# A change to a kernel

A Trainium2 kernel in Tile. Each change is traced through the code before it is run; then its result is given, and at the end why.

## The inputs

From the reference program:

~~~python
D_MODEL = 2048
BATCH = 1
SEQ = 512
DEPTH = 1
DEC_BATCH = 8
DEC_SEQ = 1
PAST_LEN = 2048
PAGE_SIZE = 128
N_META = 16
HG_WIDTH = D_MODEL // 2
AT_WIDTH = D_MODEL - HG_WIDTH
HG_DK = 128
HG_DV = 128
HG_HEADS = HG_WIDTH // HG_DV
HG_KW = HG_HEADS * HG_DK
AT_DQK = 64
AT_DV = 2 * AT_DQK
AT_HEADS = AT_WIDTH // AT_DV
AT_QKW = AT_HEADS * 2 * AT_DQK
N_BUCKETS = 32
MAX_DISTANCE = 128
MAX_EXACT = N_BUCKETS // 2
CHUNK = 64
Q_BLOCK = 128
RMS_EPS = 1e-6
NEG_INF = -1e30
PROJ_WIDTHS = [HG_KW, HG_KW, HG_WIDTH, HG_WIDTH, AT_QKW, AT_QKW, AT_WIDTH, AT_WIDTH]
D_IN = sum(PROJ_WIDTHS)
SPLIT_OFFSETS = [int(v) for v in np.cumsum(PROJ_WIDTHS)[:-1]]
kernel_name = "hymba_hgrn2_diffattn_decode_step"
_drawn_inputs = setup_inputs
def setup_inputs(seed: int = 0) -> dict:
    key = jax.random.key(seed)
    ks = jax.random.split(key, 16)
    n_pages = PAST_LEN // PAGE_SIZE
    n_phys = (5 * DEC_BATCH * n_pages + 3) // 4
    perm = jax.random.permutation(ks[5], n_phys)[:DEC_BATCH * n_pages]
    page_table = perm.reshape(DEC_BATCH, n_pages).astype(jnp.int32)
    f32 = jnp.float32
    return {
        "x_prompt": jax.random.normal(ks[0], (BATCH, SEQ, D_MODEL), f32),
        "x_sample": jax.random.normal(ks[1], (DEC_BATCH, DEC_SEQ, D_MODEL), f32),
        "cache_k": jax.random.normal(ks[2], (DEPTH, n_phys, PAGE_SIZE, AT_HEADS, 2 * AT_DQK), f32),
        "cache_v": jax.random.normal(ks[3], (DEPTH, n_phys, PAGE_SIZE, AT_HEADS, AT_DV), f32),
        "state_hgrn": 0.3 * jax.random.normal(ks[4], (DEPTH, DEC_BATCH, HG_HEADS, HG_DK, HG_DV), f32),
        "page_table": page_table,
        "meta_tokens": jax.random.normal(ks[6], (N_META, D_MODEL), f32),
        "rel_bias": 0.1 * jax.random.normal(ks[7], (N_BUCKETS, AT_HEADS), f32),
        "hgrn_lb": 0.1 * jax.random.normal(ks[8], (DEPTH + 1, HG_KW), f32),
        "norm_g": 1.0 + 0.02 * jax.random.normal(ks[9], (DEPTH, D_MODEL), f32),
        "w_in": jax.random.normal(ks[10], (DEPTH, D_MODEL, D_IN), f32) * D_MODEL ** -0.5,
        "hgrn_norm_g": 1.0 + 0.02 * jax.random.normal(ks[11], (DEPTH, HG_DV), f32),
        "diff_norm_g": 1.0 + 0.02 * jax.random.normal(ks[12], (DEPTH, AT_DV), f32),
        "diff_lambda": 0.1 * jax.random.normal(ks[13], (DEPTH, 4, AT_DQK), f32),
        "w_out": jax.random.normal(ks[14], (DEPTH, D_MODEL, D_MODEL), f32) * D_MODEL ** -0.5,
        "final_norm_g": 1.0 + 0.02 * jax.random.normal(ks[15], (D_MODEL,), f32),
    }
def setup_inputs(seed=0):
    import zlib
    import numpy as np
    out = dict(_drawn_inputs(seed))
    spreads = {}
    factors = {'rel_bias': 2.863,
     'hgrn_norm_g': 6.319,
     'diff_norm_g': 8.0,
     'diff_lambda': 8.0,
     'final_norm_g': 2.722}
    for name, (base, spread) in spreads.items():
        noise = np.random.default_rng([zlib.crc32(name.encode()), seed]).standard_normal(out[name].shape)
        drawn = base * np.exp(spread * noise) if base else spread * noise
        out[name] = __import__('jax').numpy.asarray(drawn.astype(out[name].dtype))
    for name, factor in factors.items():
        out[name] = (out[name] * factor).astype(out[name].dtype)
    return out
~~~

## The kernel

This version passes the check below. Parts that the changes do not touch are left out, as marked.

~~~python
import math
from contextlib import ExitStack
import numpy as np
import concourse.bass as bass
import concourse.tile as tile
from concourse import mybir
from concourse._compat import with_exitstack
F32 = mybir.dt.float32
F32R = mybir.dt.float32r
U32 = mybir.dt.uint32
I32 = mybir.dt.int32
AF = mybir.ActivationFunctionType
ALU = mybir.AluOpType
AX = mybir.AxisListType
P = 128
D = 2048
KC = D // P
SEQ = 512
NS = 8
NM = 16
CK = NM + SEQ + NS
CQ = SEQ + NS
S0 = SEQ
K0 = NM + SEQ
NKEY = NM + SEQ
H = 8
NPG = 16
NPHYS = 160
CHUNK = 64
EPS = 1e-6
NEG = -1e30
LAM_INIT = 0.8 - 0.6 * math.exp(-0.3 * 0)
W = 656
def rel_bucket(n):
    n = np.maximum(n, 0)
    nl = np.maximum(n, 16).astype(np.float32)
    large = 16 + (np.log(nl / np.float32(16)) / np.float32(math.log(128 / 16)) * np.float32(16)).astype(np.int32)
    return np.where(n < 16, n, np.minimum(large, 31))
def shape_constants():
# ... lines 40 to 43 left out
    scan[:, 0] = 0.0
    scan[:, NM:K0:CHUNK] = 0.0
    scan[:, K0:] = 0.0
    cst = np.concatenate([ident, pair, scan], axis=1)
    x = np.arange(W)
    dist = 400 - np.where(x < 528, x, x - W)
    strip = np.where(dist >= 0, rel_bucket(dist), 32)
    far = np.full(P, rel_bucket(np.array(129)))
    near = rel_bucket(P - np.arange(P))
    new = np.zeros(P, np.int64)
    cols = np.concatenate([strip, far, near, new])
    oh = (np.arange(33)[:, None] == cols[None, :]).astype(np.float32)
    return cst, oh
OF = W
NOH = W + 3 * P
class Counted:
    def __init__(self, eng, clock, name):
        self.eng, self.clock, self.name = eng, clock, name
# ... lines 62 to 80 left out
def ap_dtype(ap):
    return ap.dtype
@with_exitstack
def layer_kernel(ctx: ExitStack, tc: tile.TileContext, A):
    nc = tc.nc
    PSUM = bass.MemoryType.PSUM
    cp = ctx.enter_context(tc.tile_pool(name="const", bufs=1))
    big = ctx.enter_context(tc.tile_pool(name="big", bufs=1))
    wp = ctx.enter_context(tc.tile_pool(name="wp", bufs=2))
    mp = ctx.enter_context(tc.tile_pool(name="mp", bufs=1))
    sm = ctx.enter_context(tc.tile_pool(name="sm", bufs=2))
    psd = ctx.enter_context(tc.tile_pool(name="psd", bufs=3, space=PSUM))
    pst = ctx.enter_context(tc.tile_pool(name="pst", bufs=2, space=PSUM))
    pss = ctx.enter_context(tc.tile_pool(name="pss", bufs=2, space=PSUM))
    psv = ctx.enter_context(tc.tile_pool(name="psv", bufs=1, space=PSUM))
    dr = ctx.enter_context(tc.tile_pool(name="dr", bufs=1, space=bass.MemoryType.DRAM))
    clock = {"pe": 0.0, "dve": 0.0, "act": 0.0, "dma": 0.0}
    V, G, T = Counted(nc.vector, clock, "dve"), nc.gpsimd, Counted(nc.tensor, clock, "pe")
    load, store = nc.sync.dma_start, nc.scalar.dma_start
    class Act(Counted):
        def __getattr__(self, op):
            return getattr(self.eng, op) if op == "preload_act_table_set" else Counted.__getattr__(self, op)
    S = Act(nc.scalar, clock, "act")
    EXPLN = "natural_log_exp_and_others"
    S.preload_act_table_set(EXPLN)
    def tp(name):
        return pst.tile([P, 512], F32, name=name, tag="tp")
    def sc(name):
        return pss.tile([P, 512], F32, name=name, tag="sc")
    pre = ctx.enter_context(ExitStack())
    hw = pre.enter_context(tc.tile_pool(name="pre", bufs=1))
    ident = cp.tile([P, P], F32, name="ident")
# ... lines 113 to 115 left out
    def load_x(j):
        xs[j] = hw.tile([P, D], F32, name=f"x{j}", tag=f"L{j % 4}")
        load(out=xs[j], in_=A["x_prompt"][0, j * P:(j + 1) * P, :])
    grow = hw.tile([1, D], F32, name="grow", tag="grow")
    store(out=grow, in_=A["norm_g"])
    rowg = hw.tile([KC, P], F32, name="rowg", tag="rowg")
    store(out=rowg, in_=A["norm_g"][0].rearrange("(k p) -> k p", p=P))
    xs4 = hw.tile([NM + NS, D], F32, name="x4", tag="L3")
# ... lines 124 to 128 left out
    ones = cp.tile([P, P], F32, name="ones")
    G.memset(ones, 1.0)
    eps = cp.tile([P, 1], F32, name="eps")
    G.memset(eps, EPS)
    gB = hw.tile([P, D], F32, name="gB", tag="gB")
    warm = psv.tile([P, 512], F32, name="warm", tag="pv")
    def keep_warm(n):
        for _ in range(n):
            T.matmul(warm[:, :P], ones, ones, start=True, stop=True)
    GK = 4
    NPB = 6
    NG = KC // GK
    RATE = 3.0
    LEAD = 3
    def win(o):
        return A["w_in"][0, :, o * P:(o + 1) * P]
    HQ, HF, HI, HG, AQ, AK, AV, AG = (8 * i for i in range(8))
    blocks = []
    MID = NM + SEQ // 2
    hq_, hk_ = ((NM, MID), (MID, CK)), ((0, MID), (MID, CK))
    for h in range(H):
        blocks.append((f"aq{h}", win(AQ + h), hq_))
    for h in range(H):
        blocks.append((f"ak{h}", win(AK + h), hk_))
    for h in range(H):
        blocks.append((f"av{h}", win(AV + h), hk_))
    for h in range(H):
        hi_, hf_ = (f"hi{h}", win(HI + h), hk_), (f"hf{h}", win(HF + h), hk_)
        blocks += [hf_, hi_] if h == 0 else [hi_, hf_]
        blocks.append((f"hq{h}", win(HQ + h), hq_))
    for h in range(H):
        blocks.append((f"hg{h}", win(HG + h), hq_))
    for h in range(H):
        blocks.append((f"ag{h}", win(AG + h), hq_))
    NIN = len(blocks)
    LASTP = ((0, 256), (256, 384), (384, CQ))
    for n in range(KC):
        blocks.append((f"o{n}", A["w_out"][0, :, n * P:(n + 1) * P], ((0, 256), (256, CQ)) if n < KC - 1 else LASTP))
    NB = len(blocks)
    raws, parts, psums = {}, {}, {}
    def arrival(mb):
        clock["dma"] = max(clock["dma"], clock["pe"], clock["dve"]) + mb * RATE
        return clock["dma"] + 2.0
    def load_raw(i):
        b, z = divmod(i, 2)
        if b < NB:
            raws[i] = wp.tile([P, KC // 2, P], F32, name="raw", tag="raw", bufs=3)
            arrival(0.5)
            (store if i > 2 else load)(out=raws[i], in_=blocks[b][1][z * D // 2:(z + 1) * D // 2, :].rearrange("(k p) n -> p k n", p=P))
    def split(u):
# ... lines 179 to 183 left out
        hi = wp.tile([P, GK, P], F32R, name="hi", tag="hi", bufs=4)
        lo = wp.tile([P, GK, P], F32R, name="lo", tag="lo", bufs=4)
        S.copy(hi, raw)
        (V if lo_on_dve(b, g) else G).tensor_tensor(lo, raw, hi.bitcast(F32), op=ALU.subtract)
        parts[u] = (hi, lo)
        if z == 0 and i:
            load_raw(i + 2)
    def lo_on_dve(b, g):
        return b == 1 or (0 < b < 8 and g % 2 == 0) or (b >= NIN and g == 1)
    def group(u, mh, ml, only=None):
# ... lines 194 to 196 left out
        if b not in psums:
            psums[b] = [psd.tile([P, c1 - c0], F32, name="ps", tag="ps") for c0, c1 in halves]
        hi, lo = parts[u] if keep else parts.pop(u)
        for z, ((c0, c1), ps) in enumerate(zip(halves, psums[b])):
            if only not in (None, z):
                continue
            for kk in range(GK):
                k = g * GK + kk
                T.matmul(ps, hi[:, kk, :], mh[g][:, kk, c0:c1], start=k == 0, stop=False)
                T.matmul(ps, hi[:, kk, :], ml[g][:, kk, c0:c1], start=False, stop=False)
            for kk in range(GK):
                k = g * GK + kk
                T.matmul(ps, lo[:, kk, :], mh[g][:, kk, c0:c1], start=False, stop=k == KC - 1)
    load_raw(0)
    xh = [big.tile([P, GK, CK], F32R, name=f"xh{g}", tag=f"xh{g}") for g in range(NG)]
    xl = [big.tile([P, GK, CK], F32R, name=f"xl{g}", tag=f"xl{g}") for g in range(NG)]
    junk = mp.tile([P, D], mybir.dt.bfloat16, name="junk", tag="aq")
    turn = [0]
    stats = {}
    def norm_stat(j):
        n = xn[j]
        ss = stats[j] = sm.tile([P, 1], F32, name="ss", bufs=5)
        S.activation(junk[:n], xs[j][:n], AF.Square, accum_out=ss[:n])
        S.activation(ss[:n], ss[:n], AF.Ln, scale=1.0 / D, bias=eps[:n])
        S.activation(ss[:n], ss[:n], AF.Exp, scale=-0.5)
    def norm_scale(j, q):
        cs = slice(q * 512, (q + 1) * 512)
        V.scalar_tensor_tensor(xs[j][:, cs], xs[j][:, cs], stats[j], gB[:, cs], op0=ALU.mult, op1=ALU.mult)
    def to_columns(j, g):
        turn[0] += 1
        t = (tp if turn[0] % 2 else sc)("t_x")
        for kk in range(GK):
            T.transpose(t[:, kk * P:(kk + 1) * P], xs[j][:, (g * GK + kk) * P:(g * GK + kk + 1) * P], ident)
        t3 = t.rearrange("p (k c) -> p k c", c=P)
        cs = slice(NM + j * P, NM + (j + 1) * P)
        S.copy(xh[g][:, :, cs], t3)
        V.tensor_tensor(xl[g][:, :, cs], t3, xh[g][:, :, cs].bitcast(F32), op=ALU.subtract)
    load_x(2)
    load_raw(1)
# ... lines 236 to 240 left out
    for q in range(4):
        t = (tp if q % 2 else sc)("t_g")
        T.matmul(t, ones[0:1, :], grow[:, q * 512:(q + 1) * 512], start=True, stop=True)
        gb.append(t)
    tg = psd.tile([P, 512], F32, name="t_gx", tag="ps")
    T.transpose(tg[:, 0:KC], rowg, ident[:KC, :KC])
    gx = hw.tile([P, KC], F32, name="gx", tag="gx")
# ... lines 248 to 250 left out
    t = psd.tile([P, 512], F32, name="t_xs", tag="ps")
# ... lines 252 to 260 left out
    x24 = hw.tile([P, KC, 24], F32, name="x24", tag="x24")
# ... lines 262 to 264 left out
    def small_columns(g):
        for c0, c1, s0, s1 in ((0, NM, 0, NM), (K0, CK, NM, NM + NS)):
            xv = x24[:, g * GK:(g + 1) * GK, s0:s1]
            G.tensor_copy(xh[g][:, :, c0:c1], xv)
            G.tensor_tensor(xl[g][:, :, c0:c1], xv, xh[g][:, :, c0:c1].bitcast(F32), op=ALU.subtract)
# ... lines 270 to 304 left out
    rows = hw.tile([18, P], F32, name="rows", tag="rows")
# ... lines 306 to 308 left out
    oh = hw.tile([33, NOH], F32, name="oh", tag="oh")
    store(out=oh, in_=A["oh"])
    relb = hw.tile([33, H], F32, name="relb", tag="relb")
    V.memset(relb[32:33, :], NEG)
    store(out=relb[0:32, :], in_=A["rel_bias"])
    dl = hw.tile([P, 256], F32, name="dl", tag="dl")
    store(out=dl, in_=A["diff_lambda"].rearrange("a b c -> a (b c)").to_broadcast([P, 256]))
    ptab = cp.tile([1, P], I32, name="ptab")
    store(out=ptab, in_=A["page_table"].rearrange("(o s) p -> o (s p)", o=1))
    cst = cp.tile([P, P + CK], F32, name="cst")
# ... lines 319 to 321 left out
    dp = hw.tile([P, 2, 64], F32, name="dp", tag="dp")
    dlv = dl.rearrange("p (a b c) -> p a b c", a=2, b=2)
    nlam = cp.tile([P, 1], F32, name="nlam")
    lb = cp.tile([P, H], F32, name="lb")
    lb1 = cp.tile([P, H], F32, name="lb1")
    bm = cp.tile([P, 3, H], F32, name="bm")
    bdec = cp.tile([P, NPG, 2 * H], F32, name="bdec")
    b_far, b_near, b_new = bm[:, 0, :], bm[:, 1, :], bm[:, 2, :]
    rowd = dr.tile([H, W], F32, name="rowd")
    skew = dr.tile([H, P * W], F32, name="skew")
    gat = cp.tile([P, 1], F32, name="gat")
    cols = cp.tile([P, 18], F32, name="cols")
    ghg = cols[:, 16:17]
    def small_constants():
        t = tp("t_rows")
        T.transpose(t[:, :18], rows, ident[:18, :18])
        V.tensor_copy(cols, t[:, :18])
        V.tensor_scalar(gat, cols[:, 17:18], 1.0 - LAM_INIT, None, op0=ALU.mult)
        V.tensor_tensor(dp, dlv[:, :, 0, :], dlv[:, :, 1, :], op=ALU.mult)
        dsum = sm.tile([P, 2], F32, name="dsum", bufs=1)
        V.tensor_reduce(dsum, dp, axis=AX.X, op=ALU.add)
        lbm = sm.tile([P, H], F32, name="lbm", bufs=1)
        lbe = sm.tile([P, 2, H], F32, name="lbe", bufs=1)
        lbr = cols[:, 0:16].rearrange("p (r h) -> p r h", r=2)
        V.tensor_tensor(lbm, lbr[:, 0, :], lbr[:, 1, :], op=ALU.max)
        V.tensor_tensor(lbe, lbr, lbm.unsqueeze(1).to_broadcast([P, 2, H]), op=ALU.subtract)
# ... lines 348 to 350 left out
        brow = hw.tile([H, W], F32, name="brow", tag="brow")
        for c0, c1 in ((0, 512), (512, W)):
            t = tp("t_br")
            T.matmul(t[:H, :c1 - c0], relb, oh[:, c0:c1], start=True, stop=True)
            V.tensor_scalar(brow[:, c0:c1], t[:H, :c1 - c0], -1.0, None, op0=ALU.mult)
        yield
# ... lines 357 to 360 left out
        V.tensor_tensor(lb, lbe[:, 0, :], lbm, op=ALU.mult)
        V.tensor_scalar(lb1, lb, -1.0, 1.0, op0=ALU.mult, op1=ALU.add)
        yield
        store(out=rowd, in_=brow)
        t = tp("t_bm")
        for i in range(3):
            T.matmul(t[:, i * H:(i + 1) * H], oh[:, OF + i * P:OF + (i + 1) * P], relb, start=True, stop=True)
        V.tensor_copy(bm.rearrange("p m h -> p (m h)"), t[:, :3 * H])
        for c in range(2):
            bv = bdec.rearrange("p g (h c) -> p g h c", c=2)[:, :, :, c]
            V.tensor_copy(bv[:, 0:NPG - 1, :], b_far.unsqueeze(1).to_broadcast([P, NPG - 1, H]))
            V.tensor_copy(bv[:, NPG - 1, :], b_near)
        for h in range(H):
            yield
            store(out=skew[h].rearrange("(p w) -> p w", w=W), in_=rowd[h:h + 1, :].to_broadcast([P, W]))
        flag("const")
    for g in range(NG):
        group(g, xh, xl, 1)
        split(NG + g)
    aq = mp.tile([P, H, CQ], F32, name="aq")
    ak = [None] * H
    hgm = [None] * H
    akS = cp.tile([P, NS, H], F32, name="akS")
    avS = cp.tile([P, NS, H], F32, name="avS")
    oSa = cp.tile([P, NS, H], F32, name="oSa")
    oSh = cp.tile([P, H, NS], F32, name="oSh")
    wnew = cp.tile([P, NS, H], F32, name="wnew")
    snew = cp.tile([P, NS, H, 2], F32, name="snew")
    gSh = cp.tile([P, H, NS], F32, name="gSh")
    gSa = cp.tile([P, H, NS], F32, name="gSa")
    amask = [cp.tile([P, P], F32, name=f"am{i}") for i in range(2)]
    for a in amask:
        G.memset(a, 0.0)
    slot = [0]
    flags = {}
    threads = []
    pages = []
    def flag(name):
        flags[name] = slot[0]
    def spawn(gen, *after, first=False):
        threads.insert(0 if first else len(threads), [gen, list(after), 0])
    def step_threads():
        ran = False
        for th in list(threads):
            if th[2] > slot[0] or any(flags.get(f, slot[0]) >= slot[0] for f in th[1]):
                continue
            ran = True
            try:
                w = next(th[0])
                th[2] = slot[0] + (w if isinstance(w, int) else 1)
                th[1] = [] if w is None or isinstance(w, int) else [w] if isinstance(w, str) else list(w)
            except StopIteration:
                threads.remove(th)
        return ran
    UNIT, BEHIND, SOON = 1.8, 2.4, 0.0
    def fill():
        while clock["dve"] + UNIT < clock["pe"] and (done[0] >= len(ready) or ready[done[0]] < clock["pe"] + SOON) and page_step():
            pass
        clock["dve"] = max(clock["dve"], clock["pe"] - BEHIND)
    def later(slots, **k):
        def gen():
            yield slots
            store(**k)
        spawn(gen())
    qd = dr.tile([NS, H * P], F32, name="qd")
    hvd = [dr.tile([NS, P], F32, name=f"hvd{h}") for h in range(H)]
# ... lines 427 to 429 left out
    AHEAD = NPB - 1
    KA = 3
# ... lines 432 to 441 left out
    def load_pages(upto):
        while len(loaded) < min(upto, len(steps)):
            kind, s, g = steps[len(loaded)]
            i = s * NPG + g
            t = pg.tile([P, H * P], F32, name="pgt", tag="pg", bufs=NPB)
            r = nc.sync.value_load(ptab[0:1, i:i + 1], min_val=0, max_val=NPHYS - 1)
            load(out=t, in_=(ck if kind == "k" else cv)[bass.ds(r, 1), :, :].rearrange("o t c -> (o t) c"))
            loaded.append(t)
            ready.append(arrival(0.5))
    half = [0]
    qready = {}
    def load_q(s):
        if s < NS:
            qbs[s] = pg.tile([P, H * P], F32, name="qb", tag="acc" if s == 1 else "qb")
            qready[s] = arrival(0.5)
            load(out=qbs[s], in_=qd[s:s + 1, :].to_broadcast([P, H * P]))
    def page_step():
# ... lines 459 to 461 left out
        kind, s, g = steps[i]
        z = half[0]
        if z == 0:
            if kind == "k" and (flags.get("q", slot[0]) >= slot[0] or g == 0 and s >= KA and f"w{s - KA}" not in flags):
# ... lines 466 to 469 left out
            if g == 0 and kind == "k":
                scs[s] = sm.tile([P, NPG + 1, 2 * H], F32, name="scd", bufs=KA)
            elif g == 0:
                accs[s] = pg.tile([P, H, P], F32, name="acc", tag="acc")
# ... lines 474 to 480 left out
        else:
            acc, w = accs[s], ws[s]
            vt = pt.rearrange("p (h d) -> p h d", d=P)
            for h in range(z * H // 2, (z + 1) * H // 2):
                if g == 0:
                    V.tensor_scalar(acc[:, h, :], vt[:, h, :], w[:, g, h:h + 1], None, op0=ALU.mult)
                else:
                    V.scalar_tensor_tensor(acc[:, h, :], vt[:, h, :], w[:, g, h:h + 1], acc[:, h, :], op0=ALU.mult, op1=ALU.add)
        half[0] = 1 - z
        if z:
            if g == NPG - 1:
# ... lines 492 to 498 left out
            load_pages(i + 1 + AHEAD)
        return True
    def softmax_dec(s):
        sco = scs[s]
        scp = sco[:, 0:NPG, :]
        V.tensor_tensor(scp, scp, bdec, op=ALU.add)
        V.tensor_copy(sco[:, NPG, :], snew[:, s].rearrange("p h c -> p (h c)"))
        mx = sm.tile([P, 2 * H], F32, name="mx", bufs=1)
        V.tensor_reduce(mx, sco.rearrange("p g a -> p a g"), axis=AX.X, op=ALU.max)
        yield 2
        t = tp("t_mx")
        T.transpose(t[:2 * H, :P], mx, ident)
        m16 = sm.tile([2 * H, 1], F32, name="m16", bufs=1)
        V.tensor_reduce(m16, t[:2 * H, :P], axis=AX.X, op=ALU.max)
        yield 2
        t2 = tp("t_mb")
        T.matmul(t2[:, :2 * H], m16.to_broadcast([2 * H, P]), ident[:2 * H, :2 * H], start=True, stop=True)
        V.tensor_tensor(sco, sco, t2[:, :2 * H].unsqueeze(1).to_broadcast([P, NPG + 1, 2 * H]), op=ALU.subtract)
        S.activation(sco, sco, AF.Exp)
        yield 2
        rs = sm.tile([P, 2 * H], F32, name="rs", bufs=1)
        V.tensor_reduce(rs, scp.rearrange("p g a -> p a g"), axis=AX.X, op=ALU.add)
        yield 2
        t3 = tp("t_sum")
        T.matmul(t3[:, :2 * H], ones, rs, start=True, stop=True)
        cf = sm.tile([P, 2 * H], F32, name="cf", bufs=1)
        V.tensor_tensor(cf, t3[:, :2 * H], sco[:, NPG, :], op=ALU.add)
        V.reciprocal(cf, cf)
        c1 = cf.rearrange("p (h c) -> p h c", c=2)[:, :, 1]
        V.tensor_scalar(c1, c1, nlam, None, op0=ALU.mult)
        V.tensor_tensor(sco, sco, cf.unsqueeze(1).to_broadcast([P, NPG + 1, 2 * H]), op=ALU.mult)
        w = sm.tile([P, NPG, H], F32, name="wd", bufs=KA)
# ... lines 531 to 535 left out
    def pv_end(s):
        yield
        t = tp("t_o")
        for h in range(H):
            T.matmul(t[:, h:h + 1], accs[s][:, h, :], ones[:, 0:1], start=True, stop=True)
        S.copy(oSa[:, s, :], t[:, 0:H])
        flag(f"pv{s}")
    def decode_q():
        for b in range(2):
            qs = hw.tile([NS, 512], F32, name="qs", tag="t3", bufs=2)
            t = tp("t_q")
            for h in range(4):
                T.transpose(t[:NS, h * P:(h + 1) * P], aq[:, b * 4 + h, S0:S0 + NS], ident)
            S.activation(qs, t[:NS, :], AF.Copy, scale=-1.0)
            store(out=qd[:, b * 512:(b + 1) * 512], in_=qs)
# ... lines 551 to 555 left out
    def decode_snew():
        pr = sm.tile([P, NS, H], F32, name="pr", bufs=1)
        V.tensor_tensor(pr, aq[:, :, S0:S0 + NS].rearrange("p h s -> p s h"), akS, op=ALU.mult)
        yield
        for c in range(2):
            cs = slice(c * 64, (c + 1) * 64)
            t = tp("t_sn")
            T.matmul(t[:, :NS * H], ones[cs, :], pr[cs].rearrange("p s h -> p (s h)"), start=True, stop=True)
            V.tensor_tensor(snew[:, :, :, c], b_new.unsqueeze(1).to_broadcast([P, NS, H]),
                            t[:, :NS * H].rearrange("p (s h) -> p s h", h=H), op=ALU.subtract)
        flag("snew")
        yield
    def to_tok(src, h, name, tag, dst, dst_s):
        t2 = tp("t2_" + name)
        T.transpose(t2[:NM + NS, 0:P], src[:, SEQ:CK], ident)
        t = tp("t_" + name)
        for j in range(4):
            T.transpose(t[:, j * P:(j + 1) * P], src[:, j * P:(j + 1) * P], ident)
        tok = hw.tile([P, 5, P], F32, name=name, tag=tag, bufs=2)
        S.copy(tok[:NM + NS, 4, :], t2[:NM + NS, 0:P])
        S.copy(tok[:, 0:4, :].rearrange("p j d -> p (j d)"), t)
        arrival(0.25)
        store(out=dst[0, 0, 0:SEQ, h, :].rearrange("(j p) d -> p j d", p=P), in_=tok[:, 0:4, :])
        store(out=dst[0, 0, SEQ:NKEY, h, :], in_=tok[0:NM, 4, :])
        store(out=dst_s[0, :, 0, h, :], in_=tok[NM:NM + NS, 4, :])
        return tok
    def k_out(h):
        to_tok(ak[h], h, "ktok", "t5", A["k_prompt"], A["k_sample"])
        yield
    def norm_chain(o, n, g, name, sq=None):
        if sq is None:
            sq = hw.tile([P, 512], F32, name="sq", tag="t6")[:, :n]
        S.activation(sq, o, AF.Square)
        yield
        t = tp("t_" + name)
        T.matmul(t[:, :n], ones, sq, start=True, stop=True)
        S.activation(sq, t[:, :n], AF.Ln, scale=1.0 / P, bias=eps)
        S.activation(sq, sq, AF.Exp, scale=-0.5)
        yield
        fill()
        V.scalar_tensor_tensor(o, o, g, sq, op0=ALU.mult, op1=ALU.mult)
    avs = {}
    def attn_head(h):
        av = avs[h]
        strip = hw.tile([P, 528], F32, name="strip", tag="t1", bufs=2)
        flat = skew[h]
        arrival(0.25)
        load(out=strip, in_=bass.AP(tensor=flat.tensor, offset=flat.offset, ap=[[W - 1, P], [1, 528]]))
        vtok = to_tok(av, h, "vtok", "t5", A["v_prompt"], A["v_sample"])
        G.tensor_copy(avS[:, :, h], av[:, K0:CK])
        heads[h] = dict(h=h, strip=strip, vtok=vtok, nm=sm.tile([P, 3, 4], F32, name="nm"),
                        s1=sm.tile([P, 4, 2], F32, name="s1"))
        flag(f"head{h}")
        yield
    heads = {}
    def attn():
        live = {}
        for n in range(4 * H + 4):
            h, j = divmod(n, 4)
            if n < 4 * H and j == 0:
                if f"head{h}" not in flags or flags[f"head{h}"] >= slot[0]:
                    yield f"head{h}"
                head = heads[h]
            i4, i3, i2, i1 = (live.get(n - d) for d in (4, 3, 2, 1))
            if i4:
                a, jj = i4["head"], i4["j"]
                o = psv.tile([P, 512], F32, name="o", tag="pv")
                for i in range(jj + 1):
                    T.matmul(o[:, :P], a["vtok"][:, i, :], i4["wT"][:, i * P:(i + 1) * P], start=i == 0, stop=False)
                T.matmul(o[:, :P], a["vtok"][0:NM, jj + 1, :], i4["wmT"], start=False, stop=True)
                S.copy(aq[:, a["h"], jj * P:(jj + 1) * P], o[:, :P])
                if jj == 3:
                    flag(f"attn{a['h']}")
                    spawn(norm_chain(aq[:, a["h"], 0:SEQ], SEQ, gat, "ra"), f"attn{a['h']}")
                del live[n - 4]
            if i3:
                a, jj = i3["head"], i3["j"]
                L2 = (jj + 1) * P
                t = tp("t_w")
                for i in range(jj + 1):
                    T.transpose(t[:, i * P:(i + 1) * P], i3["p"][0][:, i * P:(i + 1) * P], ident)
                t2, c2 = (t, L2) if jj < 3 else (tp("t_w2"), 0)
                T.transpose(t2[:NM, c2:c2 + P], i3["p"][0][:, L2:L2 + NM], ident)
                i3["wT"] = hw.tile([P, 512], F32, name="wT", tag="t4", bufs=2)
                S.copy(i3["wT"][:, :L2], t[:, :L2])
                i3["wmT"] = sm.tile([NM, P], F32, name="wmT")
                S.copy(i3["wmT"], t2[:NM, c2:c2 + P])
            if i1:
                a, L1 = i1["head"], (i1["j"] + 1) * P + NM
                for c in range(2):
                    S.activation(i1["p"][c][:, :L1], i1["p"][c][:, :L1], AF.Exp, bias=a["nm"][:, c, i1["j"]:i1["j"] + 1], scale=-1.0,
                                 accum_out=a["s1"][:, i1["j"], c:c + 1])
            if n < 4 * H:
                L = (j + 1) * P + NM
                it = dict(head=head, j=j, p=[], sc=[], se=[])
                live[n] = it
                for c in range(2):
                    cs = slice(c * 64, (c + 1) * 64)
                    s_ = sc("sc")
                    T.matmul(s_[:, :min(L, 512)], aq[cs, h, j * P:(j + 1) * P], ak[h][cs, 0:min(L, 512)], start=True, stop=True)
                    it["sc"].append(s_)
                    if L > 512:
                        e_ = tp("se")
                        T.matmul(e_[:, :NM], aq[cs, h, j * P:(j + 1) * P], ak[h][cs, 512:L], start=True, stop=True)
                        it["se"].append(e_)
            if i2:
                a, jj = i2["head"], i2["j"]
                L1 = (jj + 1) * P + NM
                p0, p1 = i2["p"]
                r = sm.tile([P, 2], F32, name="r")
                V.reciprocal(r, a["s1"][:, jj, :])
                V.tensor_scalar(r[:, 1:2], r[:, 1:2], nlam, None, op0=ALU.mult)
                S.activation(p1[:, :L1], p1[:, :L1], AF.Copy, scale=r[:, 1:2])
            fill()
            if i2:
                V.scalar_tensor_tensor(p0[:, :L1], p0[:, :L1], r[:, 0:1], p1[:, :L1], op0=ALU.mult, op1=ALU.add)
            if n < 4 * H:
                a = head
                x0 = 384 - j * P
                for c in range(2):
                    p = hw.tile([P, NKEY], F32, name=f"p{c}", tag=f"t{2 + c}", bufs=3 - c)
                    it["p"].append(p)
                    m = 3.0e38
                    if L > 512:
                        m = a["nm"][:, 2, c:c + 1]
                        V.tensor_tensor_reduce(p[:, 512:L], it["se"][c][:, :NM], a["strip"][:, x0 + 512:x0 + L], 1.0, 3.0e38,
                                               op0=ALU.add, op1=ALU.min, accum_out=m)
                    V.tensor_tensor_reduce(p[:, :min(L, 512)], it["sc"][c][:, :min(L, 512)], a["strip"][:, x0:x0 + min(L, 512)], 1.0, m,
                                           op0=ALU.add, op1=ALU.min, accum_out=a["nm"][:, c, j:j + 1])
            yield
    fts, hvs, qes, ebs = {}, {}, {}, {}
    def tl(n, tag, bufs):
        return hw.tile([P, CK], F32, name=n, tag=tag, bufs=bufs)
    def hgrn(h):
        f = fts[h]
        kx, b = tl("hk", "t1", 2), tl("hb", "t1", 2)
        S.activation(f, f, AF.Identity, scale=lb1[:, h:h + 1], bias=lb[:, h:h + 1])
        S.activation(kx, f, AF.Identity, scale=-1.0, bias=1.0)
        S.activation(f, f, AF.Ln)
        yield f"hgrn{h - 1}" if h else None
        V.tensor_tensor_scan(b, scanm, f, 0.0, op0=ALU.mult, op1=ALU.add)
        ke, kd, eb = f, tl("kd", "t2", 3), tl("eb", "t2", 3)
        ebs[h] = eb
        S.activation(eb, b, AF.Exp)
        S.activation(ke[:, 0:K0], b[:, 0:K0], AF.Exp, scale=-1.0)
        bl = b[:, NM + CHUNK - 1:K0:CHUNK]
        G.tensor_tensor(kd[:, NM:K0].rearrange("p (c t) -> p c t", t=CHUNK), bl.unsqueeze(2).to_broadcast([P, 8, CHUNK]),
                        b[:, NM:K0].rearrange("p (c t) -> p c t", t=CHUNK), op=ALU.subtract)
        G.tensor_tensor(kd[:, 0:NM], b[:, NM - 1:NM].to_broadcast([P, NM]), b[:, 0:NM], op=ALU.subtract)
        yield
        S.activation(kd[:, 0:K0], kd[:, 0:K0], AF.Exp)
        G.tensor_tensor(ke[:, NM:K0], ke[:, NM:K0], kx[:, NM:K0], op=ALU.mult)
        yield
        G.tensor_tensor(kd[:, 0:K0], kd[:, 0:K0], kx[:, 0:K0], op=ALU.mult)
        yield f"hi{h}"
        v = hvs[h]
        t = sc("t_hv")
        T.transpose(t[:NS, 0:P], v[:, K0:CK], ident)
        T.transpose(t[:NM, P:2 * P], v[:, 0:NM], ident)
        vt = tp("t_hvt")
        for j in range(4):
            T.transpose(vt[:, j * P:(j + 1) * P], v[:, NM + j * P:NM + (j + 1) * P], ident)
        hv8 = sm.tile([NS, P], F32, name="hv8", bufs=1)
        S.copy(hv8, t[:NS, 0:P])
        store(out=hvd[h], in_=hv8)
        vkm = sm.tile([NM, 2, P], F32, name="vkm", bufs=1)
        S.copy(vkm[:, 0, :], t[:NM, P:2 * P])
        vtok = hw.tile([P, 4, P], F32, name="hvtok", tag="t5", bufs=2)
        S.copy(vtok.rearrange("p j d -> p (j d)"), vt)
        yield
        sd = pg.tile([P, NS, P], F32, name="sd", tag="pg", bufs=NPB)
        arrival(1.0)
        load(out=sd, in_=A["state_hgrn"][0, :, h].rearrange("s k v -> k s v"))
        vb = pg.tile([P, NS, P], F32, name="vb", tag="pg", bufs=NPB)
        load(out=vb, in_=hvd[h].rearrange("(o s) d -> o s d", o=1).to_broadcast([P, NS, P]))
        kt = tp("t_hkt")
        for j in range(4):
            T.transpose(kt[:, j * P:(j + 1) * P], kd[:, NM + j * P:NM + (j + 1) * P], ident)
        t = sc("t_km")
        T.transpose(t[:NM, 0:P], kd[:, 0:NM], ident)
        S.copy(vkm[:, 1, :], t[:NM, 0:P])
        ktok = hw.tile([P, 4, P], F32, name="hktok", tag="t4", bufs=2)
        S.copy(ktok.rearrange("p j d -> p (j d)"), kt)
        yield
        t = sc("t_s0")
        T.matmul(t[:, 0:P], vkm[:, 1, :], vkm[:, 0, :], start=True, stop=True)
        st = sm.tile([P, P], F32, name="st", tag="st", bufs=5)
        S.copy(st, t[:, 0:P])
        yield f"hq{h}"
        qe = qes[h]
        o = mp.tile([P, CQ], F32, name="hgm", tag=f"ak{h}")
        hgm[h] = o
        eS = eb[:, K0:CK].unsqueeze(2).to_broadcast([P, NS, P])
        kS = kx[:, K0:CK].unsqueeze(2).to_broadcast([P, NS, P])
        prev = None
        for j in range(5):
            if prev:
                am, s0, s1, jj = prev
                op = psv.tile([P, 512], F32, name="ho", tag="pv")
                T.matmul(op[:, :P], vtok[:, jj, :], am, start=True, stop=False)
                q0 = jj * P
                T.matmul(op[:, 0:CHUNK], s0, qe[:, q0:q0 + CHUNK], start=False, stop=False)
                T.matmul(op[:, CHUNK:P], s1, qe[:, q0 + CHUNK:q0 + P], start=False, stop=True)
            if j < 4:
                ks, cs = slice(NM + j * P, NM + (j + 1) * P), slice(j * P, (j + 1) * P)
                ap, u0, u1 = sc("at"), sc("up"), tp("up")
                T.matmul(ap[:, :P], ke[:, ks], qe[:, cs], start=True, stop=True)
                T.matmul(u0[:, :P], ktok[0:CHUNK, j, :], vtok[0:CHUNK, j, :], start=True, stop=True)
                T.matmul(u1[:, :P], ktok[CHUNK:P, j, :], vtok[CHUNK:P, j, :], start=True, stop=True)
            if prev:
                S.copy(o[:, jj * P:(jj + 1) * P], op[:, :P])
            prev = None
            if j < 4:
                am = amask[j % 2]
                V.copy_predicated(am, pairm, ap[:, :P])
                q0 = NM + j * P
                s0 = st
                s1 = sm.tile([P, P], F32, name="st", tag="st", bufs=5)
                V.scalar_tensor_tensor(s1, s0, eb[:, q0 + CHUNK - 1:q0 + CHUNK], u0[:, :P], op0=ALU.mult, op1=ALU.add)
                st = sm.tile([P, P], F32, name="st", tag="st", bufs=5)
                V.scalar_tensor_tensor(st, s1, eb[:, q0 + P - 1:q0 + P], u1[:, :P], op0=ALU.mult, op1=ALU.add)
                prev = (am, s0, s1, j)
            if j == 0:
# ... lines 779 to 782 left out
            if j == 4:
                arrival(0.5)
                later(2, out=A["s_prompt"][0, 0, h], in_=st)
                later(2, out=A["s_sample"][0, :, h].rearrange("s k v -> k s v"), in_=sd)
                t = tp("t_os")
                for s in range(NS):
                    T.matmul(t[:, s:s + 1], sd[:, s, :], qe[:, S0 + s:S0 + s + 1], start=True, stop=True)
                S.copy(oSh[:, h, :], t[:, 0:NS])
            yield
        flag(f"hgrn{h}")
        yield from norm_chain(o[:, 0:SEQ], SEQ, ghg, "rh")
        flag(f"hnorm{h}")
    def evac(ps, dst, name):
        for (c0, c1), p in zip(blocks[bidx[name]][2], ps):
            o_ = 0 if dst.free_size() == CK else NM
            S.activation(dst[:, c0 - o_:c1 - o_], p, AF.Copy, scale=-0.125 if name[:2] == "aq" else 1.0)
    bidx = {b[0]: i for i, b in enumerate(blocks)}
    def block_done(name, ps):
        kind, h = name[:2], int(name[2:]) if name[0] != "o" else 0
        flag(name)
        if kind == "aq":
            evac(ps, aq[:, h, :], name)
            if h == H - 1:
                spawn(decode_q(), name)
        elif kind == "ak":
            ak[h] = mp.tile([P, CK], F32, name=f"ak{h}", tag=f"ak{h}")
            evac(ps, ak[h], name)
            G.tensor_copy(akS[:, :, h], ak[h][:, K0:CK])
            spawn(k_out(h), name)
            if h == H - 1:
                spawn(decode_snew(), name)
        elif kind == "av":
            avs[h] = hw.tile([P, CK], F32, name="av", tag="t0", bufs=1)
            evac(ps, avs[h], name)
            spawn(attn_head(h), name, first=True)
            if h == 0:
                spawn(attn())
        elif kind == "hf":
            f = fts[h] = tl("hf", "t0", 1)
            for (c0, c1), p in zip(hk_, ps):
                S.activation(f[:, c0:c1], p, AF.Sigmoid)
            S.preload_act_table_set(EXPLN)
            spawn(hgrn(h), name, f"attn{h}")
        elif kind == "hi":
            hvs[h] = tl("hv", "t3", 2)
            evac(ps, hvs[h], name)
        elif kind == "hq":
            qe = qes[h] = hw.tile([P, CQ], F32, name="qe", tag="t3", bufs=2)
            eb = ebs[h]
            half = SEQ // 2
            V.tensor_tensor(qe[:, 0:half], ps[0], eb[:, NM:MID], op=ALU.mult)
            V.tensor_tensor(qe[:, half:SEQ], ps[1][:, 0:half], eb[:, MID:K0], op=ALU.mult)
            V.tensor_copy(qe[:, S0:CQ], ps[1][:, half:half + NS])
        elif kind in ("hg", "ag"):
            g = hw.tile([P, CQ], F32, name="gate", tag="t3", bufs=2)
            for (c0, c1), p in zip(hq_, ps):
                S.activation(g[:, c0 - NM:c1 - NM], p, AF.Silu)
            mix, gs = (hgm[h], gSh) if kind == "hg" else (aq[:, h, :], gSa)
            if name == blocks[NIN - 1][0]:
                for _ in gate(g, mix, gs[:, h, :], True):
                    pass
                flag("gates")
            else:
                spawn(gate(g, mix, gs[:, h, :]), name)
        else:
            out_block(int(name[1:]), ps)
    def gate(g, mix, gs, last=False):
        e = V if last else G
        e.tensor_tensor(mix[:, 0:SEQ], mix[:, 0:SEQ], g[:, 0:SEQ], op=ALU.mult)
        e.tensor_copy(gs, g[:, S0:CQ])
        yield
    mh, ml = [None] * NG, [None] * NG
    def mixed(k):
        return hgm[k] if k < H else aq[:, k - H, :]
    def mix_split(k, c0, c1):
        g, kk = divmod(k, GK)
        if mh[g] is None:
            mh[g] = big.tile([P, GK, CQ], F32R, name=f"mh{g}", tag=f"xh{g}")
            ml[g] = big.tile([P, GK, CQ], F32R, name=f"ml{g}", tag=f"xl{g}")
        hi, lo = mh[g][:, kk, c0:c1], ml[g][:, kk, c0:c1]
        S.copy(hi, mixed(k)[:, c0:c1])
        V.tensor_tensor(lo, mixed(k)[:, c0:c1], hi.bitcast(F32), op=ALU.subtract)
    def decode_norm(k0):
        o, g, gs = (oSh.rearrange("p h s -> p (h s)"), ghg, gSh) if k0 == 0 else (oSa.rearrange("p s h -> p (s h)"), gat, gSa)
        if k0:
            V.tensor_tensor(wnew, wnew, avS, op=ALU.mult)
            V.tensor_tensor(oSa, oSa, wnew, op=ALU.add)
        sq = sm.tile([P, NS * H], F32, name="sqs", bufs=1)
        yield from norm_chain(o, NS * H, g, "rs", sq)
        flag(f"dnorm{k0}")
    def decode_mix(k0):
        gs, ov = (gSh, oSh) if k0 == 0 else (gSa, oSa.rearrange("p s h -> p h s"))
        V.tensor_tensor(gs, gs, ov, op=ALU.mult)
        for g in range(2):
            gg = k0 // GK + g
            gv = gs[:, g * GK:(g + 1) * GK, :]
            V.tensor_copy(mh[gg][:, :, S0:CQ], gv)
            V.tensor_tensor(ml[gg][:, :, S0:CQ], gv, mh[gg][:, :, S0:CQ].bitcast(F32), op=ALU.subtract)
    NQ = 4
    QW = D // NQ
    xr, xsm, stat = {}, {}, {}
    def out_load(q):
        xr[q] = hw.tile([P, 4, QW], F32, name=f"xr{q}", tag=f"xr{q}")
        load(out=xr[q], in_=A["x_prompt"][0, :, q * QW:(q + 1) * QW].rearrange("(j p) d -> p j d", p=P))
        xsm[q] = hw.tile([NS, QW], F32, name=f"xsm{q}", tag=f"xsm{q}")
        load(out=xsm[q], in_=A["x_sample"][:, 0, q * QW:(q + 1) * QW])
    def out_block(n, ps):
        y = hw.tile([P, CQ], F32, name="y", tag="y", bufs=2)
        S.copy(y[:, 0:256], ps[0])
        S.copy(y[:, 256:CQ], ps[1])
        spawn(out_tok(n, y), f"o{n}")
    def squares(q, j0, j1, s):
        for j in range(j0, j1):
            square(xr[q][:, j, :], P, stat[0][:, j, q:q + 1], j % 2)
        if s:
            square(xsm[q], NS, stat[0][:NS, 4, q:q + 1], 0)
    def square(x, n, out, on_act):
        if on_act:
            junk = sc("junk")
            S.activation(junk[:n, :QW], x, AF.Square, accum_out=out)
        else:
            V.tensor_tensor_reduce(vjunk[:n], x, x, 1.0, 0.0, op0=ALU.mult, op1=ALU.add, accum_out=out)
    def add_res(n, y, j0, j1, s):
        q, c = divmod(n, KC // NQ)
        cs = slice(c * P, (c + 1) * P)
        t = tp("t_y")
        for j in range(j0, j1):
            T.transpose(t[:, j * P:(j + 1) * P], y[:, j * P:(j + 1) * P], ident)
        xc = xr[q][:, j0:j1, cs]
        V.tensor_tensor(xc, xc, t[:, j0 * P:j1 * P].rearrange("p (j d) -> p j d", d=P), op=ALU.add)
        if s:
            t = tp("t_ys")
            T.transpose(t[:NS, :P], y[:, S0:CQ], ident)
            V.tensor_tensor(xsm[q][:, cs], xsm[q][:, cs], t[:NS, :P], op=ALU.add)
    def out_tok(n, y):
        q, c = divmod(n, KC // NQ)
        add_res(n, y, 0, 4, True)
        if c == KC // NQ - 1:
            yield
            squares(q, 0, 4, True)
            yield
            gq = gfin[:, q * QW:(q + 1) * QW]
            G.tensor_tensor(xr[q], xr[q], gq.unsqueeze(1).to_broadcast([P, 4, QW]), op=ALU.mult)
            G.tensor_tensor(xsm[q], xsm[q], gq[:NS], op=ALU.mult)
        yield
    def out_last(z, ps):
        n, ql = KC - 1, NQ - 1
        c0, c1 = LASTP[z]
        j0, j1 = c0 // P, min(c1, SEQ) // P
        last = z == len(LASTP) - 1
        if z == 0:
            stat["y"] = hw.tile([P, CQ], F32, name="y", tag="y", bufs=2)
            stat["r"] = sm.tile([P, 5], F32, name="rfin", bufs=1)
            V.memset(stat["r"], 1.0)
        y, r = stat["y"], stat["r"]
        S.copy(y[:, c0:c1], ps)
        add_res(n, y, j0, j1, last)
        squares(ql, j0, j1, last)
# ... lines 941 to 944 left out
        S.activation(rs, rs, AF.Ln, scale=1.0 / D, bias=eps)
        S.activation(rs, rs, AF.Exp, scale=-0.5)
# ... lines 947 to 970 left out
    for u in range(NG, (NB - 1) * NG):
        slot[0] += 1
        b, g = divmod(u, NG)
        if b == 5 and g == 0:
# ... lines 975 to 977 left out
            pg = mid.enter_context(tc.tile_pool(name="pg", bufs=1))
            hw = mid.enter_context(tc.tile_pool(name="hw", bufs=1))
        if b == NIN and g == 0:
# ... lines 981 to 987 left out
            hw = ctx.enter_context(tc.tile_pool(name="epi", bufs=1))
            gfin = hw.tile([P, D], F32, name="gfin")
            store(out=gfin, in_=A["final_norm_g"].rearrange("(o d) -> o d", o=1).to_broadcast([P, D]))
            stat[0] = sm.tile([P, 5, NQ], F32, name="stat", bufs=1)
            out_load(0)
            vjunk = hw.tile([P, QW], F32, name="vjunk")
# ... lines 994 to 998 left out
        if b == NIN - 1 and g > 0:
            for k in range((g - 1) * GK, g * GK):
                mix_split(k, 0, SEQ)
        if g == NG - 1:
            block_done(blocks[b][0], psums.pop(b))
            if b == NIN - 1:
                for k in range(g * GK, KC):
                    mix_split(k, 0, SEQ)
        step_threads()
        fill()
# ... lines 1009 to 1019 left out
    for ins in list(nc.cur_bb.bb.instructions):
        e = ins.engine
        if e in last:
            tc.add_manual_dep(ins, last[e].name, mybir.DependencyInfo(mybir.DependencyClass.NoSync, mybir.DependencyReason.DATA),
                              reason="order of issue")
        last[e] = ins
_INS = ["x_prompt", "x_sample", "cache_k", "cache_v", "state_hgrn", "page_table", "meta_tokens", "rel_bias",
        "hgrn_lb", "norm_g", "w_in", "hgrn_norm_g", "diff_norm_g", "diff_lambda", "w_out", "final_norm_g"]
_OUTS = [("y_prompt", (1, SEQ, D)), ("y_sample", (NS, 1, D)), ("k_prompt", (1, 1, NM + SEQ, H, P)),
         ("v_prompt", (1, 1, NM + SEQ, H, P)), ("s_prompt", (1, 1, H, P, P)), ("k_sample", (1, NS, 1, H, P)),
         ("v_sample", (1, NS, 1, H, P)), ("s_sample", (1, NS, H, P, P))]
def kernel(**inputs):
# ... lines 1032 to 1037 left out
    for n, a in given.items():
        arrays[f"in_{n}"] = a
        aps[n] = nc.dram_tensor(f"in_{n}", a.shape, mybir.dt.from_np(a.dtype), kind="ExternalInput").ap()
    for n, shape in _OUTS:
        aps[n] = nc.dram_tensor(f"out_{n}", shape, F32, kind="ExternalOutput").ap()
# ... lines 1043 to 1047 left out
~~~

## The check

Each version is built for the chip and then run in the instruction-level simulator with its race detector on. The run must end, and the outputs must be finite and agree with the reference within bounds. A version can fail by a data race, a semaphore race, a deadlock, NaN or inf, wrong values, a read of memory that it has not written, or a refusal by the build. The simulator fills memory that was never written with NaN and refuses most reads of bytes that still belong to an earlier tile. Tile gives a tile its slot at its first write; tiles of one tag take their slots in the order in which the code first writes them, while other ready work may be reordered; a deadlock over slots is found when the kernel is built. The race detector takes semaphore waits and drains, with what follows from them, as order. Queue order serves between TensorE's matmuls and transposes, except in the row-tile case below; on another engine it does not order a compute instruction's write after an earlier compute instruction's read, whatever the distance. It also counts as data races, when nothing orders them, two engines on one PSUM bank and 32-partition quadrant, reads included; two matmuls from different row tiles of one tiling mode into one bank and quadrant; and two Pool instructions in which different Q7 cores both read or both write the same 16 partitions, the cores being counted from each operand's start partition. A wait on an engine's compute instruction covers its earlier compute instructions. Most reads of SBUF or PSUM bytes last written under another tensor's name are refused, padding included.

## Change 1, to the kernel above

~~~diff
--- before.py
+++ after.py
@@ -389,7 +389,8 @@
     gSh = cp.tile([P, H, NS], F32, name="gSh")
     gSa = cp.tile([P, H, NS], F32, name="gSa")
     amask = [cp.tile([P, P], F32, name=f"am{i}") for i in range(2)]
-    for a in amask:
+    ktail = [cp.tile([P, 2 * NM], F32, name=f"kt{i}") for i in range(2)]
+    for a in amask + ktail:
         G.memset(a, 0.0)
     slot = [0]
     flags = {}
@@ -603,6 +604,9 @@
         load(out=strip, in_=bass.AP(tensor=flat.tensor, offset=flat.offset, ap=[[W - 1, P], [1, 528]]))
         vtok = to_tok(av, h, "vtok", "t5", A["v_prompt"], A["v_sample"])
         G.tensor_copy(avS[:, :, h], av[:, K0:CK])
+        for c in range(2):
+            cs = slice(c * 64, (c + 1) * 64)
+            G.tensor_copy(ktail[h % 2][cs, c * NM:(c + 1) * NM], ak[h][cs, SEQ:NKEY])
         heads[h] = dict(h=h, strip=strip, vtok=vtok, nm=sm.tile([P, 3, 4], F32, name="nm"),
                         s1=sm.tile([P, 4, 2], F32, name="s1"))
         flag(f"head{h}")
@@ -647,17 +651,17 @@
                                  accum_out=a["s1"][:, i1["j"], c:c + 1])
             if n < 4 * H:
                 L = (j + 1) * P + NM
-                it = dict(head=head, j=j, p=[], sc=[], se=[])
+                it = dict(head=head, j=j, p=[], sc=[])
                 live[n] = it
                 for c in range(2):
                     cs = slice(c * 64, (c + 1) * 64)
                     s_ = sc("sc")
                     T.matmul(s_[:, :min(L, 512)], aq[cs, h, j * P:(j + 1) * P], ak[h][cs, 0:min(L, 512)], start=True, stop=True)
                     it["sc"].append(s_)
-                    if L > 512:
-                        e_ = tp("se")
-                        T.matmul(e_[:, :NM], aq[cs, h, j * P:(j + 1) * P], ak[h][cs, 512:L], start=True, stop=True)
-                        it["se"].append(e_)
+                if L > 512:
+                    e_ = tp("se")
+                    T.matmul(e_[:, :2 * NM], aq[:, h, j * P:(j + 1) * P], ktail[h % 2], start=True, stop=True)
+                    it["se"] = [e_[:, 0:NM], e_[:, NM:2 * NM]]
             if i2:
                 a, jj = i2["head"], i2["j"]
                 L1 = (jj + 1) * P + NM
@@ -678,7 +682,7 @@
                     m = 3.0e38
                     if L > 512:
                         m = a["nm"][:, 2, c:c + 1]
-                        V.tensor_tensor_reduce(p[:, 512:L], it["se"][c][:, :NM], a["strip"][:, x0 + 512:x0 + L], 1.0, 3.0e38,
+                        V.tensor_tensor_reduce(p[:, 512:L], it["se"][c], a["strip"][:, x0 + 512:x0 + L], 1.0, 3.0e38,
                                                op0=ALU.add, op1=ALU.min, accum_out=m)
                     V.tensor_tensor_reduce(p[:, :min(L, 512)], it["sc"][c][:, :min(L, 512)], a["strip"][:, x0:x0 + min(L, 512)], 1.0, m,
                                            op0=ALU.add, op1=ALU.min, accum_out=a["nm"][:, c, j:j + 1])
@@ -830,9 +834,9 @@
             qe = qes[h] = hw.tile([P, CQ], F32, name="qe", tag="t3", bufs=2)
             eb = ebs[h]
             half = SEQ // 2
-            V.tensor_tensor(qe[:, 0:half], ps[0], eb[:, NM:MID], op=ALU.mult)
-            V.tensor_tensor(qe[:, half:SEQ], ps[1][:, 0:half], eb[:, MID:K0], op=ALU.mult)
-            V.tensor_copy(qe[:, S0:CQ], ps[1][:, half:half + NS])
+            S.copy(qe[:, 0:half], ps[0])
+            S.copy(qe[:, half:CQ], ps[1])
+            (G).tensor_tensor(qe[:, 0:SEQ], qe[:, 0:SEQ], eb[:, NM:K0], op=ALU.mult)
         elif kind in ("hg", "ag"):
             g = hw.tile([P, CQ], F32, name="gate", tag="t3", bufs=2)
             for (c0, c1), p in zip(hq_, ps):
~~~

### Trace

1. The hunks in order.
 - Constants: adds `ktail`, two `[P, 32]` F32 tiles `kt0`, `kt1` in pool `cp`, zeroed by `G.memset` with `amask`.
 - `attn_head`: two Pool copies, `ak[h][cs, 512:528]` into `ktail[h % 2][cs, c*16:(c+1)*16]`, partitions 0-63 and 64-127.
 - `attn`, scores: for L > 512 (j = 3, L = 528) two K=64 matmuls into two `tp` tiles become one K=128 matmul, N=32, into one `tp` tile; `it["se"]` becomes two slices.
 - `attn`, reduce: the operand is `it["se"][c]`.
 - `block_done`, "hq": three Vector instructions from PSUM become two ScalarE copies to SBUF and one Pool multiply in place on `qe`.

2. Tile naming and slots. `ktail` uses names `kt0` and `kt1`; the passing code names `amask` tiles `am{i}` in the same comprehension form with explicit `name`, so the tag follows the name or the variable. Could both share one slot with bufs=1? `ident`, `ones` and `am0/am1` live in a bufs=1 pool; `am0` and `am1` are both used to the end in `hgrn` by `amask[j % 2]`, each after the other was written, so the tag follows `name` there, and the same holds for `kt0` and `kt1`. Growth is 2 × 128 bytes per partition; small, so no sum is made.

3. The memsets write all 32 columns on 128 partitions. The copies for c=0 write partitions 0-63, columns 0-15; for c=1 partitions 64-127, columns 16-31. The other quarters stay zero for ever, since every later head overwrites the same two quarters. The matmul reads `[128, 32]`: all bytes written under the name `kt0`/`kt1`. Column 0-15 of the result is the sum over partitions 0-63 of aq·ak plus 64 zero products: the score of c=0. Columns 16-31 give c=1. `aq[:, h, 384:512]` is finite, so zero products add zero. The arithmetic matches the old pair.

4. Key range: the old matmul used `ak[h][cs, 512:L]` with L = 3·128+128+16 = 528. `SEQ:NKEY` = 512:528. It matches.

5. Is `ak[h]` still the key at copy time? `hgm` takes tag `ak{h}` in `hgrn(h)`, spawned after `attn{h}`. `attn_head(h)` runs after `av{h}`, before `attn` passes head h through `flag(f"head{h}")`, so the copy is traced earlier than `hgm`. `ak[h]` was set in block "ak", earlier. Tile's release waits on all accessors, including this one.

6. Two buffers over eight heads: does head h+2's copy overwrite `ktail` before head h's matmul is traced? The tail of head h is read at n = 4h+3. `attn_head(h+2)` is traced after block av{h+2}, one block being 4 slots. `attn` advances one n per slot at best. Attention on head h starts after `head{h}`: for head 0, spawned at the block av0 end, slot s. `attn_head(0)` is inserted first, and runs in a slot after flag av0: slot s+1. `attn` was spawned with no `after`, and starts at slot s, where `head0` is not flagged, so it yields "head0". It runs at s+2 (flag must be below the current slot): n=0 at s+2, n=3 at s+5. `attn_head(1)` is traced at s+5, flagged there; n=4 at s+6. `attn_head(2)` is at s+9, n=7 at s+9. In slot s+9 both `attn_head(2)`, first in the list, and n=7 of head 1 occur; they use kt0 and kt1. Head 0's read was at s+5, earlier than s+9. Head 1's `attn_head(3)` at s+13 comes after s+9. So the read is before the overwrite in trace order, with a margin of four slots, provided that each thread advances once per `step_threads` call.

7. Can `attn` slip? It yields a bare value per n, so next slot is +1. It waits only on `head{h}`. With spacing 4 per block (av, then hf/hi/hq blocks follow), av blocks are consecutive, NG=4 units each. The slot count goes up by one per `u`. `step_threads` may also be called in elided lines near the end, and the call can only run threads that are due. No slip accumulates. With only one buffer (h % 1) the s+5 copy for head 1 would come before n=3 in the same slot, which explains the two buffers.

8. Ordering of writes: Pool copy into kt after the PE read is a cross-engine WAR, tracked by Tile's access history. The memset followed by the copy, both Pool: same partitions per core, and Tile tracks the WAW. The two copies act on disjoint partitions 0-63 and 64-127, so on cores 0-3 and 4-7. Each has operands with equal start partitions, so each core both reads and writes its own 16. No core pair overlaps.

9. PSUM tags. `se` used two `tp` allocations, now one; pst has bufs=2. `e_` is read by Vector in the same step n, after `fill()`. Between them no other `tp` is allocated in the i2 block; `page_step` has parts unseen. Before, two were held at this point, so one held is easier. Row tiles: the new matmul spans all four row groups; it goes to its own bank, and the two half-height `sc` matmuls go to separate tiles with different banks. No row-tile conflict.

10. The matmul's F32 operands: lhsT `aq` [128, 128], rhs [128, 32]; out `[128, 32]`. Legal. `tensor_tensor_reduce` in0 is PSUM `[P,16]`, in1 strip in SBUF: one PSUM input.

11. The hq hunk. `ps` shapes: `hq_` = ((16,272),(272,536)), widths 256 and 264. `qe[:, 0:256]` takes ps[0]; `qe[:, 256:520]` takes 264 columns. CQ = 520: matches. The Pool multiply covers `qe[:, 0:512]` with `eb[:, 16:528]`, K0 = 528: 512 wide. Columns 512-519 remain raw, as the old tensor_copy left them. MID − NM = 256, so the halves agree.

12. Pool operands are all SBUF; no PSUM. The in-place output equals in0 exactly on the same partitions, elementwise, so it does not cross cores. `eb` is from `ebs[h]`: written in `hgrn(h)` by `S.activation(eb, b, AF.Exp)` over all CK columns. Is `ebs[h]` set before block hq{h}? The old lines read `ebs[h]` at the same point, which is a trace-time key with unchanged slots.

13. Readers of `qe`: the `hgrn` matmuls, after `yield f"hq{h}"`, later in trace; they wait on Pool for columns 0-511 and ScalarE or Pool for 512-519. Tile forms those RAW edges. Later readers of `eb` (the s1, st scalars among them) only read. Tags: `qe` is t3, bufs 2, first written by `S.copy` instead of Vector, in the same code position; no reorder of first writes within t3.

14. Could the added edge form a cycle? Lines at the end chain the instructions of an engine in traced order. The Pool multiply waits on two ScalarE copies and `eb`, all traced earlier; the ScalarE copies wait on PE groups traced earlier and on the t3 slot, whose former holder's readers are traced earlier. The Pool copies in `attn_head` wait on `ak[h]` and on the PE read of h−2, also earlier (step 6). `to_tok` in the same function waits the same way. Every edge goes backwards in trace order, so no cycle arises.

15. `S.copy` goes through `Counted`, whose body is partly left out; `S.copy` with PSUM source occurs elsewhere. Copy is in every table set, by the Trainium skill's page on activation LUTs, so no set switch or missing function arises.

16. Weighing: no fault follows. The riskiest access is the `ktail[h % 2]` overwrite against head h−2's tail matmul; slot s+9 against s+5 closes it, with Tile's WAR wait. A residual risk lies in unseen scheduling lines. The forecast is a pass.

Verdict before the run: it passes the check (chance of passing: 88 in 100).

### Result

The version passed the check.

## Why change 1 passed

A near version failed with a data race:

~~~text
PsumBankConflict: PSUM bank conflict (core 0): PE WRITE(se_3538) and the earlier PE WRITE(se_3538) both use PSUM bank 3, partitions 0-31, and nothing orders them: the earlier instruction is PE instruction #1919 and engine PE is only synchronized with PE instructions through #1915. PSUM collision: two Tensor Engine matmuls from different row tiles (stationary operands at SBUF partitions 0 and 64, tiling mode 64x128) write the same PSUM bank quadrant (partitions 0-127 and 0-127) without ordering. The PE array runs different row tiles of one tiling mode concurrently; on trn2 this is NRT error 1004 (PSUM_COLLISION) at 4 or more fp32 columns per matmul and silently wrong sums at 1-2 columns.
[cut]
~~~

From that version to this one:

~~~diff
--- before.py
+++ after.py
@@ -390,5 +390,6 @@
     gSa = cp.tile([P, H, NS], F32, name="gSa")
     amask = [cp.tile([P, P], F32, name=f"am{i}") for i in range(2)]
-    for a in amask:
+    ktail = [cp.tile([P, 2 * NM], F32, name=f"kt{i}") for i in range(2)]
+    for a in amask + ktail:
         G.memset(a, 0.0)
     slot = [0]
@@ -604,4 +605,7 @@
         vtok = to_tok(av, h, "vtok", "t5", A["v_prompt"], A["v_sample"])
         G.tensor_copy(avS[:, :, h], av[:, K0:CK])
+        for c in range(2):
+            cs = slice(c * 64, (c + 1) * 64)
+            G.tensor_copy(ktail[h % 2][cs, c * NM:(c + 1) * NM], ak[h][cs, SEQ:NKEY])
         heads[h] = dict(h=h, strip=strip, vtok=vtok, nm=sm.tile([P, 3, 4], F32, name="nm"),
                         s1=sm.tile([P, 4, 2], F32, name="s1"))
@@ -648,5 +652,5 @@
             if n < 4 * H:
                 L = (j + 1) * P + NM
-                it = dict(head=head, j=j, p=[], sc=[], se=[])
+                it = dict(head=head, j=j, p=[], sc=[])
                 live[n] = it
                 for c in range(2):
@@ -655,9 +659,8 @@
                     T.matmul(s_[:, :min(L, 512)], aq[cs, h, j * P:(j + 1) * P], ak[h][cs, 0:min(L, 512)], start=True, stop=True)
                     it["sc"].append(s_)
-                    if L > 512:
-                        se = tp("se") if c == 0 else se
-                        e_ = se[:, c * NM:(c + 1) * NM]
-                        T.matmul(e_, aq[cs, h, j * P:(j + 1) * P], ak[h][cs, 512:L], start=True, stop=True)
-                        it["se"].append(e_)
+                if L > 512:
+                    e_ = tp("se")
+                    T.matmul(e_[:, :2 * NM], aq[:, h, j * P:(j + 1) * P], ktail[h % 2], start=True, stop=True)
+                    it["se"] = [e_[:, 0:NM], e_[:, NM:2 * NM]]
             if i2:
                 a, jj = i2["head"], i2["j"]
~~~

The place most easily broken is the tail score tile. Both 16-column scores of j = 3 now share one PSUM tile, hence one bank. In the near version two matmuls filled it: `T.matmul(e_, aq[cs, h, j * P:(j + 1) * P], ak[h][cs, 512:L], ...)` with `cs` at partitions 0 and 64, both into `se`. Those are different row tiles, and the message names exactly that pair: two PE writes to `se_3538`, "stationary operands at SBUF partitions 0 and 64, tiling mode 64x128", unordered.

The rule that decides is in the message and in the Trainium skill's PSUM page: TensorE writes from different row tiles of one tiling mode into one bank and quadrant collide when nothing orders them, and queue order does not separate them.

Here a single matmul writes all 32 columns: `T.matmul(e_[:, :2 * NM], aq[:, h, j * P:(j + 1) * P], ktail[h % 2], start=True, stop=True)`. Its contraction covers 128 partitions, so no second row tile writes that tile. The values stay right because `for a in amask + ktail:` zeroes both tiles and the copies fill only `ktail[h % 2][cs, c * NM:(c + 1) * NM]`, so each half's cross terms are zero. The kernel before the change was protected by a separate `tp("se")` per half.

The trace in hindsight. The forecast was right. Step 9 decided it: "the new matmul spans all four row groups". Steps 3, 4 and 6 add the zero quarters, the key range 512:528 and the two-buffer margin.

Step 8 is false in "so on cores 0-3 and 4-7" and "No core pair overlaps". The cores are counted from each operand's start partition, so the c = 1 copy, which starts at partition 64, runs on cores 0-3, while the full-height memset wrote partitions 64-127 of the same tile with cores 4-7. Different cores do write the same partitions there, so order between the two instructions is needed; the detector reported no unordered pair.

Step 7 holds on the printed lines: the eight av blocks are consecutive, four units each, and the hf/hi/hq blocks come after them. Its "No slip accumulates" rests partly on left-out lines.

Steps 2 and 15 rested on left-out `__getattr__` or builder tag behaviour. The pass settles tags, slots and the `qe` hunk in the simulator; the chip was not run.

To carry over. When two K=64 matmuls from partitions 0 and 64 are merged to share one PSUM tile, check that a single matmul over all 128 partitions writes it, with zeros in the cross quarters of the moving operand, or that a wait or an explicit drain orders the two, rather than two unordered row tiles writing one bank.
